# A change to a kernel

A Trainium2 kernel in Tile. Each change is traced through the code before it is run; then its result is given, and at the end why.

## The inputs

From the reference program:

~~~python
D_MODEL = 1024
BATCH = 1
SEQ = 1024
DEPTH = 2
GRID_W = 64
CTX_LEN = 256
HEAD_DIM = 64
ATTN_HEADS = (D_MODEL // 2) // HEAD_DIM
ATTN_KV_HEADS = 2
ATTN_WIDTH = ATTN_HEADS * HEAD_DIM
KV_WIDTH = ATTN_KV_HEADS * HEAD_DIM
Q_BLOCK = 128
ROPE_THETA = 10000.0
HG_DIM = 64
HG_HEADS = (D_MODEL // 4) // HG_DIM
HG_WIDTH = HG_HEADS * HG_DIM
HG_CHUNK = 64
F_MIN = 1e-30
FT_DIM = 64
FT_GROUPS = (D_MODEL // 4) // FT_DIM
FT_WIDTH = FT_GROUPS * FT_DIM
MIX_WIDTH = ATTN_WIDTH + HG_WIDTH + FT_WIDTH
PROJ_WIDTH = ATTN_WIDTH + 2 * KV_WIDTH + 5 * HG_WIDTH + FT_WIDTH
D_FF = 2816
CONV_W = 3
ALPHA = (2 * DEPTH) ** 0.25
BETA = (8 * DEPTH) ** -0.25
EPS = 1e-6
kernel_name = 'hymba_style_hgrn2_fnet_gqa_prefix_dit'
_drawn_inputs = setup_inputs
def setup_inputs(seed: int = 0) -> dict:
    key = jax.random.key(seed)
    ks = jax.random.split(key, 21)
    f32 = jnp.float32
    def nrm(k, shape, s):
        return jax.random.normal(k, shape, f32) * s
    return {
        'x': nrm(ks[0], (BATCH, SEQ, D_MODEL), 1.0),
        'c': nrm(ks[1], (BATCH, D_MODEL), 1.0),
        'ctx': nrm(ks[2], (BATCH, CTX_LEN, D_MODEL), 1.0),
        'c_ctx': nrm(ks[3], (D_MODEL,), 1.0),
        'w_ada': nrm(ks[4], (DEPTH, D_MODEL, 6 * D_MODEL), 0.5 * D_MODEL ** -0.5),
        'b_ada': nrm(ks[5], (DEPTH, 6 * D_MODEL), 0.02),
        'w_in': nrm(ks[6], (DEPTH, D_MODEL, PROJ_WIDTH), D_MODEL ** -0.5),
        'q_norm': 1.0 + nrm(ks[7], (DEPTH, HEAD_DIM), 0.02),
        'k_norm': 1.0 + nrm(ks[8], (DEPTH, HEAD_DIM), 0.02),
        'hg_lb': nrm(ks[9], (DEPTH, 2, HG_WIDTH), 0.5),
        'hg_norm': 1.0 + nrm(ks[10], (DEPTH, HG_DIM), 0.02),
        'ft_w': nrm(ks[11], (DEPTH, FT_GROUPS, FT_DIM, FT_DIM), FT_DIM ** -0.5),
        'w_out': nrm(ks[12], (DEPTH, MIX_WIDTH, D_MODEL), BETA * MIX_WIDTH ** -0.5),
        'ln1_g': 1.0 + nrm(ks[13], (DEPTH, D_MODEL), 0.02),
        'ln1_b': nrm(ks[14], (DEPTH, D_MODEL), 0.02),
        'w_up': nrm(ks[15], (DEPTH, D_MODEL, 2 * D_FF), D_MODEL ** -0.5),
        'conv_w': nrm(ks[16], (DEPTH, CONV_W, 2 * D_FF), CONV_W ** -0.5),
        'conv_b': nrm(ks[17], (DEPTH, 2 * D_FF), 0.02),
        'w_down': nrm(ks[18], (DEPTH, D_FF, D_MODEL), BETA * D_FF ** -0.5),
        'ln2_g': 1.0 + nrm(ks[19], (DEPTH, D_MODEL), 0.02),
        'ln2_b': nrm(ks[20], (DEPTH, D_MODEL), 0.02),
    }
def setup_inputs(seed=0):
    import zlib
    import numpy as np
    out = dict(_drawn_inputs(seed))
    spreads = {}
    factors = {'ctx': 8.0,
     'c_ctx': 8.0,
     'b_ada': 5.413,
     'q_norm': 8.0,
     'k_norm': 8.0,
     'hg_lb': 8.0,
     'hg_norm': 30.217,
     'conv_b': 8.0}
    for name, (base, spread) in spreads.items():
        noise = np.random.default_rng([zlib.crc32(name.encode()), seed]).standard_normal(out[name].shape)
        drawn = base * np.exp(spread * noise) if base else spread * noise
        out[name] = __import__('jax').numpy.asarray(drawn.astype(out[name].dtype))
    for name, factor in factors.items():
        out[name] = (out[name] * factor).astype(out[name].dtype)
    return out
~~~

## The kernel

This version passes the check below. Parts that the changes do not touch are left out, as marked.

~~~python
from contextlib import ExitStack, nullcontext
from itertools import chain, product
import numpy as np
import concourse.bass as bass
import concourse.tile as tile
from concourse import mybir
from concourse.masks import make_identity
from concourse._compat import with_exitstack
F32 = mybir.dt.float32
F32R = mybir.dt.float32r
I32 = mybir.dt.int32
AF = mybir.ActivationFunctionType
# ... lines 13 to 15 left out
P = 128
# ... lines 17 to 20 left out
T = CTX + SEQ
NT = T // P
NCT = CTX // P
DEPTH = 2
HD = 64
# ... lines 26 to 44 left out
C_Q, C_KV, C_HQ, C_HI, C_FF, C_FB, C_HG, C_FT = 0, 512, 768, 1024, 1280, 1536, 1792, 2048
# ... lines 46 to 72 left out
def hybrid_backbone_kernel(ctx: ExitStack, tc: tile.TileContext, A: dict, out: bass.AP):
    nc = tc.nc
    def pool(name, bufs=1, **kw):
# ... lines 76 to 88 left out
    nc.scalar.copy(identr, ident)
# ... lines 90 to 101 left out
    def w_split(src, shape, hp=None, tag="", bufs=3, eng=None, rp=None, nraw=2):
# ... lines 103 to 106 left out
        nc.scalar.copy(hi, raw)
# ... lines 108 to 153 left out
    def condition_columns(pp):
# ... lines 155 to 157 left out
        nc.scalar.activation(out=scol[:, :, 0], in_=cols["ccol"], func=AF.Silu)
        nc.scalar.activation(out=scol[:, :, 1], in_=cols["cccol"], func=AF.Silu)
    def parameter_columns(pp):
# ... lines 161 to 179 left out
        nc.scalar.activation(out=lbt, in_=lbt, func=AF.Exp)
        nc.vector.tensor_tensor(out=lb, in0=lbt[:, 0:4], in1=lbt[:, 4:8], op=ALU.add)
        nc.vector.reciprocal(out=lb, in_=lb)
        nc.vector.tensor_tensor(out=lb, in0=lb, in1=lbt[:, 4:8], op=ALU.mult)
        nc.vector.tensor_scalar(out=omlb, in0=lb, scalar1=-1.0, scalar2=1.0, op0=ALU.mult, op1=ALU.add)
# ... lines 185 to 187 left out
    def ada(l, i, u, rp, nraw, tag, bank):
        acc = psu([P, 256], "pada", bank)
        wsrc = A["w_ada"][l].rearrange("k (i g u n) -> i u k g n", i=3, g=4, u=2)
        for k in range(KD):
            _, raw = w_raw(wsrc[i, u, k * P:(k + 1) * P], (4, 256), rp, nraw, tag)
            for g in range(4):
                nc.tensor.matmul(acc[32 * g:32 * g + 32, :], lhsT=scol[:, k, :], rhs=raw[:, g, :],
# ... lines 195 to 203 left out
        nc.vector.tensor_tensor(out=row, in0=acc, in1=bias, op=ALU.add)
        dst = ada_d[l].rearrange("s (i g u n) -> i u s g n", i=3, g=4, u=2)
        for g in range(4):
            nc.sync.dma_start(out=dst[i, u, :, g, :], in_=row[32 * g:32 * g + 2, :])
# ... lines 208 to 219 left out
    def mod_cols(l, which, ln, s):
# ... lines 221 to 229 left out
        nc.vector.tensor_tensor(out=b, in0=bb, in1=a, op=ALU.mult)
        nc.vector.tensor_tensor(out=b, in0=b, in1=sh, op=ALU.add)
        nc.vector.tensor_tensor(out=a, in0=a, in1=g, op=ALU.mult)
# ... lines 233 to 239 left out
    def put_T(yt, dst, c0, pp, bufs=2, tag="u"):
        for half in range(2):
            t = transposed(yt, half, tag)
            st = pp.tile([P, 4, P], F32, tag="stT", bufs=bufs, name="stT")
            if half:
                nc.vector.tensor_copy(st, t.rearrange("p (q n) -> p q n", q=4))
            else:
                nc.scalar.copy(st, t.rearrange("p (q n) -> p q n", q=4))
            nc.sync.dma_start(
                out=dst[half * 512:(half + 1) * 512, c0:c0 + P].rearrange("(q p) n -> p q n", p=P), in_=st
            )
    def modulate(hi, lo, raw, src, cols, eng):
        a, b = cols
        nc.vector.tensor_scalar(out=raw, in0=src, scalar1=a, scalar2=b, op0=ALU.mult, op1=ALU.add)
        nc.scalar.copy(hi, raw)
# ... lines 255 to 264 left out
    BLK = [(0, CTX), (CTX, 512), (CTX + 512, 512)]
# ... lines 266 to 290 left out
    def project_xs(ww, hT, use, tiles, acc_tile, stages):
        wv = [next(ww), next(ww)]
        for i in tiles:
            b, o = blk_of(i)
            acc = acc_tile([P, 256], "pxs")
            for k in range(KD):
                w = wv[k // 4]
                mm3(acc, (hT[b][0][:, k, o:o + P], hT[b][1][:, k, o:o + P]),
                    (w[0][:, k % 4, :], w[1][:, k % 4, :]), k == 0, k == KD - 1)
            stages.push(use(i, acc))
            yield 2.7
    def project_ws(ww, hT, dst, blks, acc_tile, st, stages, block_first=False, keep=None):
        wv = {}
        for x, y in product(blks, range(2)) if block_first else product(range(2), blks):
            b, cc = (x, y) if block_first else (y, x)
            if cc not in wv:
                wv[cc] = next(ww)
            wh, wl = wv[cc]
            o, n = BLK[b]
            acc = acc_tile([P, 512], "pws")
            for k in range(KD):
                mm3(acc[:, 0:n], (wh[:, k, :], wl[:, k, :]), (hT[b][0][:, k, :], hT[b][1][:, k, :]),
# ... lines 313 to 315 left out
            t = st.tile([P, 512], F32, tag="ev", bufs=2, name="ev")
            if keep:
                keep(t[:, 0:n], acc[:, 0:n], cc)
            elif cc % 2:
                nc.vector.tensor_copy(t[:, 0:n], acc[:, 0:n])
            else:
                nc.scalar.copy(t[:, 0:n], acc[:, 0:n])
            nc.sync.dma_start(out=dst[cc, :, o:o + n], in_=t[:, 0:n])
            stages.push(None)
            yield 2.5e-3 * n
    def project_qkv(l, ww, hT, st, S, bg, tiles):
        xs_tiles = [i for i in tiles if l == 0 or i >= NCT]
        gq = st.tile([P, 2, HD], F32, name="gq")
        nc.sync.dma_start(out=gq[:, 0, :], in_=A["q_norm"][l, :].partition_broadcast(P))
        nc.sync.dma_start(out=gq[:, 1, :], in_=A["k_norm"][l, :].partition_broadcast(P))
        nc.vector.tensor_scalar(out=gq[:, 1, :], in0=gq[:, 1, :], scalar1=8.0, scalar2=None, op0=ALU.mult)
        def norm_rope(i, acc, nh, gi, tab):
            w = nh * HD
            av = acc.rearrange("p (h c) -> p h c", h=nh)
            sq = st.tile([P, 256], F32, tag="sq", bufs=1, name="sq")
            sv = sq[:, 0:w].rearrange("p (h c) -> p h c", h=nh)
            nc.scalar.activation(out=sv, in_=av, func=AF.Square)
            ss = st.tile([P, 4], F32, tag="ss", bufs=4, name="ss")
            nc.vector.tensor_reduce(out=ss[:, 0:nh], in_=sv, axis=AX.X, op=ALU.add)
            rsqrt(ss[:, 0:nh], ss[:, 0:nh], 64 * EPS)
            qa = st.tile([P, 256], F32, tag="qa", bufs=3, name="qa")
            qav = qa[:, 0:w].rearrange("p (h c) -> p h c", h=nh)
            if i < NCT:
                nc.vector.tensor_tensor(out=qav, in0=av, in1=gq[:, gi, None, :].to_broadcast([P, nh, HD]), op=ALU.mult)
            else:
                x = i - NCT
                qb = st.tile([P, 256], F32, tag="qb", bufs=2, name="qb")
                nc.vector.tensor_tensor(out=qav, in0=av, in1=tab[:, x, 0, None, :].to_broadcast([P, nh, HD]), op=ALU.mult)
                q5 = acc.rearrange("p (h a r f) -> p h a r f", h=nh, a=2, r=2)
                b5 = qb[:, 0:w].rearrange("p (h a r f) -> p h a r f", h=nh, a=2, r=2)
                s5 = tab[:, x, 1, :].rearrange("p (a r f) -> p a r f", a=2, r=2)
                for r in range(2):
                    nc.vector.tensor_tensor(
                        out=b5[:, :, :, r, :], in0=q5[:, :, :, 1 - r, :],
                        in1=s5[:, None, :, r, :].to_broadcast([P, nh, 2, 16]), op=ALU.mult)
                nc.vector.tensor_tensor(out=qa[:, 0:w], in0=qa[:, 0:w], in1=qb[:, 0:w], op=ALU.add)
            yield
            nc.vector.tensor_tensor(out=qav, in0=qav, in1=ss[:, 0:nh, None].to_broadcast([P, nh, HD]), op=ALU.mult)
            return qav
        def rope_table(gi, nm):
            tab = st.tile([P, SEQ // P, 2, HD], F32, tag="ropeg", bufs=2, name=nm)
            nc.sync.dma_start(out=tab[:, :, 0, :], in_=A["k_cos"].rearrange("(i p) c -> p i c", p=P))
            nc.sync.dma_start(out=tab[:, :, 1, :], in_=A["k_sin"].rearrange("(i p) c -> p i c", p=P))
            nc.gpsimd.tensor_tensor(
                out=tab[:, :, 0, :], in0=tab[:, :, 0, :],
                in1=gq[:, gi, None, :].to_broadcast([P, SEQ // P, HD]), op=ALU.mult)
            gv = gq[:, gi, :].rearrange("p (a r f) -> p a r f", a=2, r=2)
            tv = tab.rearrange("p i w (a r f) -> p i w a r f", a=2, r=2)
            for r in range(2):
                nc.gpsimd.tensor_tensor(
                    out=tv[:, :, 1, :, r, :], in0=tv[:, :, 1, :, r, :],
                    in1=gv[:, None, :, 1 - r, :].to_broadcast([P, SEQ // P, 2, 16]), op=ALU.mult)
            return tab
        KT, V = S["KT"], S["V"]
        ktab, qtab = rope_table(1, "ktab"), rope_table(0, "qtab")
        def started(g):
            next(g)
            return g
        def use_kv(i, acc):
            vv = acc[:, 128:256].rearrange("p (h c) -> p h c", h=2)
            nc.scalar.copy(V[:, i, :, 0, :], vv)
            nc.scalar.copy(V[:, i, :, 2, :], vv)
            nc.vector.tensor_tensor(out=V[:, i, :, 1, :], in0=vv, in1=f32(V[:, i, :, 0, :]), op=ALU.subtract)
            kr = yield from norm_rope(i, acc[:, 0:128], 2, 1, ktab)
            k3 = st.tile([P, 2, 3, HD], F32R, tag="k3", bufs=4, name="k3")
            nc.scalar.copy(k3[:, :, 0, :], kr)
            nc.vector.tensor_tensor(out=k3[:, :, 1, :], in0=kr, in1=f32(k3[:, :, 0, :]), op=ALU.subtract)
            nc.scalar.copy(k3[:, :, 2, :], kr)
            yield
            t = psu([P, 4, P], "pkt", "d")
            for h in range(2):
                for w in range(2):
                    nc.tensor.transpose(t[:, 2 * h + w, :].bitcast(F32R),
                                        in_=k3[:, h, w:w + 2, :].rearrange("p a c -> p (a c)"), identity=identr)
            nc.vector.tensor_copy(KT[:, :, i * P:(i + 1) * P], t)
        def use_q(half, i, acc):
            qr = yield from norm_rope(i, acc, 4, 0, qtab)
            s2 = st.tile([P, 4, 2, HD], F32R, tag="s2", bufs=4, name="s2")
            nc.scalar.copy(s2[:, :, 0, :], qr)
            nc.gpsimd.tensor_tensor(out=s2[:, :, 1, :], in0=qr, in1=f32(s2[:, :, 0, :]), op=ALU.subtract)
            yield
            t = psu([P, 4, P], "pqt", "d")
            for h in range(4):
                nc.tensor.transpose(t[:, h, :].bitcast(F32R), in_=s2[:, h, :, :].rearrange("p a c -> p (a c)"),
                                    identity=identr)
            qt = st.tile([P, 4, P], F32R, tag="qt", bufs=2, name="qt")
            nc.scalar.copy(qt, t)
            nc.sync.dma_start(out=S["QT"][i][:, 4 * half:4 * half + 4, :], in_=f32(qt))
        def forget(d):
            def keep(t, acc, cc):
                nc.scalar.activation(out=t, in_=acc, func=AF.Sigmoid)
                if l > 0:
                    lb, omlb = lbs
                    x = 2 * d + cc
                    nc.vector.tensor_scalar(out=t, in0=t, scalar1=omlb[:, x:x + 1], scalar2=lb[:, x:x + 1],
                                            op0=ALU.mult, op1=ALU.add)
                nc.vector.tensor_scalar(out=t, in0=t, scalar1=F_MIN, scalar2=None, op0=ALU.max)
            return keep
        def silu(t, acc, cc):
            nc.scalar.activation(out=t, in_=acc, func=AF.Sigmoid)
            nc.vector.tensor_tensor(out=t, in0=t, in1=acc, op=ALU.mult)
        stages = Stages()
        ws = lambda name, blks, keep: project_ws(ww, hT, S[name], blks, psu, st, stages, False, keep)
        xs = lambda use, tl: project_xs(ww, hT, lambda i, acc: started(use(i, acc)), tl, psu, stages)
        if l > 0:
            for _ in project_ws(ww, hT, S["hq"], (2, 1), psu, st, stages, True, silu):
                next(bg, None)
        for part in (xs(use_kv, tiles), xs(lambda i, acc: use_q(0, i, acc), xs_tiles),
                     xs(lambda i, acc: use_q(1, i, acc), xs_tiles), ws("sf", (0, 1, 2), forget(0)),
                     ws("sb", (0, 1, 2), forget(1))) + (() if l else (ws("hq", (0, 1, 2), silu),)):
            for _ in part:
                next(bg, None)
        stages.flush()
    def project_rest(l, ww, hT, st, S, psn):
        xs_tiles = range(NT) if l == 0 else range(NCT, NT)
# ... lines 436 to 449 stand in the diff
    def attention(l, S, ap, psn, finished):
        KT, V = S["KT"], S["V"]
        units = [(i, pr) for i in TILES if l == 0 or i >= NCT for pr in range(NH // 2)]
        state = {}
        def keys(i):
            return NCT if i < NCT else NT
        def score(i, pr):
            nk = keys(i)
            segs = [(s, min(512, nk * P - s)) for s in range(0, nk * P, 512)]
            ns = len(segs)
            if pr == 0:
                qt = ap.tile([P, NH, P], F32R, tag="qt", bufs=1, name="qt")
                nc.gpsimd.dma_start(out=qt, in_=S["QT"][i])
                su = ap.tile([P, NH, 3], F32, tag="su", bufs=2, name="su")
                state["q", i] = qt, su
            qt, su = state["q", i]
            kv = pr // 2
            ps2 = []
            for h in (2 * pr, 2 * pr + 1):
                mx = ap.tile([P, 4], F32, tag="mx", bufs=4, name="mx")
                sc, p = [], []
                for j, (s0, n) in enumerate(segs):
                    t = psn.tile([P, 512], F32, tag="s", bufs=3, name="ps_s")
                    with ahead("qk"):
                        nc.tensor.matmul(t[:, 0:n], lhsT=qt[:, h, :], rhs=KT[:, 2 * kv + 1, s0:s0 + n], start=True, stop=False)
                        nc.tensor.matmul(t[:, 0:n], lhsT=qt[:, h, :], rhs=KT[:, 2 * kv, s0:s0 + n], start=False, stop=True)
                    with ahead("max"):
                        nc.vector.tensor_reduce(out=mx[:, j:j + 1], in_=t[:, 0:n], axis=AX.X, op=ALU.max)
                    sc.append(t)
                with ahead("max"):
                    nc.vector.tensor_reduce(out=mx[:, 3:4], in_=mx[:, 0:ns], axis=AX.X, op=ALU.max, negate=True)
                for j, (s0, n) in enumerate(segs):
                    t = ap.tile([P, n], F32, tag=f"p{n}", bufs=P_BUFS[n], name="p")
                    with ahead("exp"):
                        nc.scalar.activation(out=t, in_=sc[j][:, 0:n], func=AF.Exp, bias=mx[:, 3:4],
                                             accum_out=su[:, h, j:j + 1])
                    p += [t[:, c:c + P] for c in range(0, n, P)]
                ps2.append(p)
                yield 0.84e-3 * nk * P
            state["p", i, pr] = ps2
            if pr == NH // 2 - 1:
                rs = ap.tile([P, NH], F32, tag="rs", bufs=2, name="rs")
                nc.vector.tensor_reduce(out=rs, in_=su[:, :, 0:ns], axis=AX.X, op=ALU.add)
                nc.vector.reciprocal(out=rs, in_=rs)
                t = psn.tile([P, 512], F32, tag="g", bufs=2, name="ps_rs")
                nc.tensor.transpose(t[0:NH, 0:P], in_=rs, identity=ident)
                rt = ap.tile([NH, P], F32, tag="rst", bufs=2, name="rst")
                nc.vector.tensor_copy(rt, t[0:NH, 0:P])
                nc.sync.dma_start(out=S["rs"][:, i * P:(i + 1) * P], in_=rt)
        def value(i, pr):
            nk = keys(i)
            kv = pr // 2
            ps2 = state.pop(("p", i, pr))
            o = psn.tile([P, 256], F32, tag="o", bufs=1, name="ps_o")
            for s2 in range(nk // 2):
                t = psn.tile([P, 2, 2, P], F32, tag="pt", bufs=2, name="ps_t")
                with ahead("pt"):
                    for ss in range(2):
                        for h in range(2):
                            nc.tensor.transpose(t[:, ss, h, :], in_=ps2[h][2 * s2 + ss], identity=ident)
                ph = ap.tile([P, 2, 256], F32R, tag="ph", bufs=2, name="ph")
                pl = ap.tile([P, 2, 256], F32R, tag="pl", bufs=2, name="pl")
                tv = t.rearrange("p s h n -> p s (h n)")
                with ahead("split"):
                    nc.scalar.copy(ph, tv)
                    nc.vector.tensor_tensor(out=pl, in0=tv, in1=f32(ph), op=ALU.subtract)
                with ahead("pv"):
                    for ss in range(2):
                        s = 2 * s2 + ss
                        nc.tensor.matmul(o, lhsT=V[:, s, kv, 1:3, :].rearrange("p a c -> p (a c)"), rhs=pl[:, ss, :],
                                         start=(s == 0), stop=False)
                        nc.tensor.matmul(o, lhsT=V[:, s, kv, 0:2, :].rearrange("p a c -> p (a c)"), rhs=ph[:, ss, :],
                                         start=False, stop=(s == nk - 1))
                yield 0.88
            oa = ap.tile([HD, 256], F32, tag="oa", bufs=1, name="oa")
            ob = ap.tile([HD, 256], F32, tag="ob", bufs=2, name="ob")
            nc.scalar.copy(oa, o[64:128, :])
            nc.vector.tensor_tensor(out=ob, in0=o[0:64, :], in1=oa, op=ALU.add)
            nc.sync.dma_start(
                out=S["mixA"][pr * P:(pr + 1) * P, i * P:(i + 1) * P].rearrange("(h v) n -> v h n", v=HD),
# ... lines 530 to 567 left out
    def fourier(l, S, fp, psn, stream):
# ... lines 569 to 595 left out
        for i in range(2):
            f = fp.tile([P, SEQ], F32, tag="f", bufs=2, name="f")
            nc.sync.dma_start(out=f[:, 0:n], in_=S["ft"][i, :, off:off + n])
# ... lines 599 to 609 left out
            nc.vector.tensor_scalar(out=altc[:, i, 2:3], in0=altc[:, i, 2:3], scalar1=fe[:, h:h + 1], scalar2=nrm,
                                    op0=ALU.add, op1=ALU.mult)
            for e, src in ((0, fe), (1, fo)):
# ... lines 613 to 616 left out
                nc.scalar.copy(at[:, 0:nk, e, i * P:(i + 1) * P], t[:, 0:h].rearrange("p (k c) -> p k c", c=P))
# ... lines 618 to 626 left out
        for e, c in ((0, "ct"), (1, "st")):
# ... lines 628 to 630 left out
        for i in range(2):
# ... lines 632 to 636 left out
            nc.scalar.copy(qs[:, 0:h], q[:, 0:h])
# ... lines 638 to 647 left out
            nc.sync.dma_start(out=S["mixF"][i * P:(i + 1) * P, off:off + n], in_=res[:, i, 0:n])
            yield 2.0
    def recurrence(l, S, gp2, gp, psum):
# ... lines 651 to 658 left out
        nc.vector.tensor_scalar(out=ghg, in0=ghg, scalar1=8.0, scalar2=None, op0=ALU.mult)
# ... lines 660 to 663 left out
        stz = [[gp2.tile([P, 2, P], F32, name=f"st{d}{b}") for b in range(2)] for d in range(2)]
# ... lines 665 to 675 left out
        def advance(st, first, tot, u, i):
            nst = stz[st][i % 2]
            old = stz[st][(i + 1) % 2]
            for c in range(2):
                for r in range(2):
# ... lines 681 to 683 left out
                    else:
                        nc.vector.scalar_tensor_tensor(out=nst[b, c, b], in0=old[b, c, b], scalar=tot[b, c:c + 1],
                                                       in1=u(c, r), op0=ALU.mult, op1=ALU.add)
# ... lines 687 to 689 left out
        def load_gates(b):
# ... lines 691 to 693 left out
            for d, t in ((0, sgc[:, 0]), (1, sgc[:, 1]), ("q", qc)):
                if t is not None:
                    nc.sync.dma_start(out=t[:, :, 0:n],
                                      in_=S["hq" if d == "q" else ("sf", "sb")[d]][:, :, o:o + n].rearrange("c p n -> p c n"))
            gates[b] = sgc, qc
        def pair_steps(i):
# ... lines 700 to 704 left out
            nc.sync.dma_start(out=vt, in_=S["hv"][i:i + 2].rearrange("i p c -> p i c"))
            q = qc[:, :, o:o + 2 * P] if need_o else None
            W = gp.tile([P, 4, 2, 2 * P], F32, tag="W", bufs=2, name="W")
            nc.vector.tensor_scalar(out=W[:, 2:4], in0=sg, scalar1=-1.0, scalar2=1.0, op0=ALU.mult, op1=ALU.add)
            tv = sg.rearrange("p d c (b r) -> p d c b r", r=2)
            if need_o:
                kc = gp.tile([P, 2, 2 * P], F32, tag="kc", bufs=2, name="kc")
                nc.gpsimd.tensor_tensor(out=kc, in0=W[:, 2], in1=W[:, 3], op=ALU.add)
                for d in range(2):
                    nc.gpsimd.tensor_tensor(out=W[:, d], in0=q, in1=sg[:, d], op=ALU.mult)
# ... lines 715 to 717 left out
                for e, t in enumerate(scores(lambda p, c, o: kc[p, c, o:o + 32], 32, lambda p, c, o: q[p, c, o:o + 32])):
                    nc.scalar.copy(near[:, e], t)
                yield 0.6
            for v in range(NLEV):
# ... lines 722 to 724 left out
                if need_o:
                    if h < 32:
                        kc = gp.tile([P, 2, 2 * P], F32, tag="kc", bufs=2, name="kc")
                        k5 = kc.rearrange("p c (b r h) -> p c b r h", r=2, h=h)
                        for r in range(2):
                            nc.scalar.copy(k5[:, :, :, r, :], W5[:, 2 + r, :, :, r, :])
# ... lines 731 to 740 left out
                    for e, t in enumerate(ts):
                        if h < 32:
                            nc.vector.copy_predicated(
                                out=near[:, e].rearrange("p x c n -> p (x c) n"),
                                mask=mask[:, v, None, :].to_broadcast([P, 4, 32]), data=t.rearrange("p x c n -> p (x c) n"))
                        elif h == 32:
                            nc.scalar.copy(next_[:, e], t)
                        else:
                            for b in (0, 64):
                                nc.scalar.copy(at[b:b + 64, e, :, :, 64 - b:128 - b], t[b:b + 64])
                    if h == 32:
                        for b in range(0, P, 32):
                            for src, o in ((near, b), (next_, b ^ 32)):
                                nc.vector.tensor_copy(at[b:b + 32, :, :, :, o:o + 32], src[b:b + 32])
                    yield 0.6
                for (w, side, d) in ((0, 1, 0), (1, 0, 1), (3, 1, 1), (2, 0, 0)):
                    if w < 2 and not need_o:
                        continue
                    eng = nc.vector if w == 0 else nc.gpsimd
                    w5 = W5[:, w, :, :, side, :]
                    eng.tensor_tensor(out=w5, in0=w5, in1=tv[:, d, :, :, 1 - side, None].to_broadcast([P, 2, nb, h]), op=ALU.mult)
                tot = gp.tile([P, 2, 2, P], F32, tag="tot", bufs=3, name="tot")
                nc.vector.tensor_tensor(out=tot[:, :, :, 0:nb], in0=tv[:, :, :, :, 0], in1=tv[:, :, :, :, 1], op=ALU.mult)
                if nb > 2:
                    tv = tot[:, :, :, 0:nb].rearrange("p d c (b r) -> p d c b r", r=2)
                yield 0.2
            if need_o:
                nc.scalar.copy(a2all[:, :, i * P:(i + 2) * P], W[:, 1])
            for x in range(2):
                xs = slice(x * P, (x + 1) * P)
                t = pg([P, 4, P], "pkt")
                for d in range(2):
                    for c in range(2):
                        nc.tensor.transpose(t[:, 2 * d + c, :], in_=W[:, 2 + d, c, xs], identity=ident)
                kt = gp.tile([P, 4, P], F32, tag="kt", bufs=1, name="kt")
                nc.scalar.copy(kt, t)
                yield 0.6
                if need_o:
                    t = pg([P, HG, HD], "po")
                    st = stf[0]
                    for c in range(2):
                        if st is not None:
                            nc.tensor.matmul(t[:, 2 * c:2 * c + 2, :], lhsT=W[:, 0, c, xs], rhs=st[:, c, :],
                                             start=True, stop=False)
                        for e in range(2):
                            hh = 2 * c + e
                            nc.tensor.matmul(t[:, hh, :], lhsT=at[:, e, x, c, :], rhs=vt[:, x, hh * HD:(hh + 1) * HD],
                                             start=(st is None), stop=(st is None or e == 1))
                    nc.scalar.copy(opart[:, i + x, :], t.rearrange("p h c -> p (h c)"))
                t = pg([P, 2, 2, P], "pu2")
                for d in range(2):
                    for c in range(2):
                        nc.tensor.matmul(t[:, d, c, :], lhsT=kt[:, 2 * d + c, :], rhs=vt[:, x, c * P:(c + 1) * P],
                                         start=True, stop=True)
                stf[0] = advance(0, stf[0] is None, tot[:, 0, :, x], lambda c, r: t[64 * r:64 * r + 64, 0, c, 64 * r:64 * r + 64],
                                 i + x)
                for r in range(2):
                    pb = slice(64 * r, 64 * r + 64)
                    nc.scalar.copy(ub[pb, i + x], t[pb, 1, :, pb])
                nc.vector.tensor_copy(totb[:, i + x, :], tot[:, 1, :, x])
                yield 2.1
        waiting = list(range(0, NT, 2))
        live = []
        while live or waiting:
            if waiting and (not live or len(live) < 2 and live[-1][1] >= HG_STAGGER):
                i = waiting.pop(0)
                if blk_of(i)[0] not in gates:
                    load_gates(blk_of(i)[0])
                live.append([pair_steps(i), 0.0])
            for g in list(live):
                c = next(g[0], None)
                if c is None:
                    live.remove(g)
                else:
                    g[1] += c
                    yield c
        stb = [None, 0]
        def back_head(i):
            gt = None
            if l == 0 or i >= NCT:
# ... lines 821 to 827 stand in the diff
                        nc.tensor.matmul(t[:, 2 * c:2 * c + 2, :], lhsT=a2all[:, c, i * P:(i + 1) * P], rhs=stb[0][:, c, :],
                                         start=True, stop=True)
                    nc.vector.tensor_tensor(out=opart[:, i, :], in0=opart[:, i, :], in1=t.rearrange("p h c -> p (h c)"), op=ALU.add)
            stb[0] = advance(1, stb[0] is None, totb[:, i, :], lambda c, r: ub[64 * r:64 * r + 64, i, c, :], stb[1])
            stb[1] += 1
            if gt is not None:
                ov = opart[:, i, :].rearrange("p (h c) -> p h c", h=HG)
                sq = gp2.tile([P, HG, HD], F32, tag="sq", bufs=2, name="sq")
                nc.scalar.activation(out=sq, in_=ov, func=AF.Square)
                ss = gp2.tile([P, HG], F32, tag="ss", bufs=2, name="ss")
                nc.vector.tensor_reduce(out=ss, in_=sq, axis=AX.X, op=ALU.add)
                rsqrt(ss, ss, 64 * EPS)
                for hh in range(HG):
                    nc.vector.scalar_tensor_tensor(out=ov[:, hh, :], in0=ov[:, hh, :], scalar=ss[:, hh:hh + 1], in1=ghg,
                                                   op0=ALU.mult, op1=ALU.mult)
                nc.gpsimd.tensor_tensor(out=gt, in0=gt, in1=opart[:, i, :], op=ALU.mult)
            return gt
        def back_tail(gt, hi, lo):
            t = pg([P, 2, P], "pr")
            for c in range(2):
                nc.tensor.transpose(t[:, c, :], in_=gt[:, c * P:(c + 1) * P], identity=ident)
            nc.scalar.copy(hi, t)
            nc.vector.tensor_tensor(out=lo, in0=t, in1=f32(hi), op=ALU.subtract)
        S["back"] = back_head, back_tail
    def bcast_row(pp, src, nm, tag, scale=None):
        t = pp.tile([P, D], F32, tag=tag, bufs=1, name=nm)
        nc.sync.dma_start(out=t, in_=src.partition_broadcast(P))
        if scale is not None:
            nc.scalar.mul(t, t, scale)
        return t
    def post_half(pp, r, acc, half, g, bufs=2):
        sl = slice(half * 512, half * 512 + 512)
        tmp = pp.tile([P, 512], F32, tag="tmp", bufs=bufs, name="tmp")
        nc.vector.tensor_tensor(out=tmp, in0=acc, in1=g[:, sl], op=ALU.mult)
        nc.vector.tensor_tensor(out=r[:, sl], in0=r[:, sl], in1=tmp, op=ALU.add)
    def load_resid(pp, src, ga, ba, bufs=4, after=None, engs=None):
        r = pp.tile([P, D], F32, tag="r", bufs=bufs, name="r")
        if after is not None:
            nc.scalar.copy(r[:, 0:1], after)
        nc.sync.dma_start(out=r, in_=src)
        if ga is None:
            nc.scalar.mul(r, r, ALPHA)
        else:
            e0, e1 = engs or (nc.gpsimd, nc.gpsimd)
            e0.tensor_tensor(out=r, in0=r, in1=ga, op=ALU.mult)
            e1.tensor_tensor(out=r, in0=r, in1=ba, op=ALU.add)
        return r
    def run(steps):
        for _ in steps:
            pass
    def normalise(pp, r, bn=None):
        run(normalise_steps(pp, r, bn))
    def normalise_steps(pp, r, bn=None, after=None):
        if bn is None:
            bn = pp.tile([P, 2, 6], F32, tag="bn", bufs=3, name="bn")
            for half in range(2):
                nc.vector.bn_stats(out=bn[:, half, :], in_=r[:, half * 512:half * 512 + 512])
        mv = pp.tile([P, 2], F32, tag="mv", bufs=3, name="mv")
        nc.vector.bn_aggr(out=mv, in_=bn.rearrange("p a b -> p (a b)"))
        rstd = pp.tile([P, 1], F32, tag="rstd", bufs=3, name="rstd")
        rsqrt(rstd, mv[:, 1:2], EPS)
        yield
        nb = pp.tile([P, 1], F32, tag="nb", bufs=3, name="nb")
        if after is not None:
            nc.scalar.copy(nb, after())
        nc.vector.tensor_scalar(out=nb, in0=mv[:, 0:1], scalar1=rstd, scalar2=-1.0, op0=ALU.mult, op1=ALU.mult)
        nc.scalar.activation(out=r, in_=r, func=AF.Identity, scale=rstd, bias=nb)
    def out_tile(l, i, S, pa, late, wo, src, y1, yT):
        cs = slice(i * P, (i + 1) * P)
        head, tail = S["back"]
        gt = head(i)
        if src is None:
            return
        mr = pa.tile([P, 6, P], F32, tag="mr", bufs=2, name="mr")
        nc.sync.dma_start(out=mr[:, 4:6, :], in_=S["mixF"][:, cs].rearrange("(k p) n -> p k n", p=P))
        nc.sync.dma_start(out=mr[:, 0:4, :], in_=S["mixA"][:, cs].rearrange("(k p) n -> p k n", p=P))
        rb = pa.tile([P, 4, P], F32, tag="rb", bufs=1, name="rb")
        rsrc = S["rs"].rearrange("(k e) n -> e k n", e=2)
        for e in range(2):
            nc.sync.dma_start(out=rb[64 * e:64 * e + 64], in_=rsrc[e][:, cs].partition_broadcast(64))
        nc.vector.tensor_tensor(out=mr[:, 0:4, :], in0=mr[:, 0:4, :], in1=rb, op=ALU.mult)
        mh = pa.tile([P, KD, P], F32R, tag="mh", bufs=2, name="mh")
        ml = pa.tile([P, KD, P], F32R, tag="ml", bufs=2, name="ml")
        nc.scalar.copy(mh[:, 0:6, :], mr)
        nc.vector.tensor_tensor(out=ml[:, 0:6, :], in0=mr, in1=f32(mh[:, 0:6, :]), op=ALU.subtract)
        yield
        tail(gt, mh[:, 6:8, :], ml[:, 6:8, :])
# ... lines 915 to 959 left out
    def conv(l, j, part, o, u):
        n = o.shape[-1]
        c = part * NJ + j
        nc.scalar.activation(out=o, in_=u[:, 1:1 + n], func=AF.Identity,
                             scale=convw[l][1][:, c:c + 1], bias=convb[l][:, c:c + 1])
        for tap in (0, 2):
            nc.vector.scalar_tensor_tensor(out=o, in0=u[:, tap:tap + n], scalar=convw[l][tap][:, c:c + 1], in1=o,
                                           op0=ALU.mult, op1=ALU.add)
    def ffn_up(l, blk, fp, h, w, deferred):
        n = blk[4]
        actr = fp.tile([P, NJ, n], F32, tag="actr", bufs=1, name="actr")
        for j in range(NJ):
# ... lines 972 to 977 left out
            nc.scalar.activation(out=cv[1], in_=cv[1], func=AF.Silu)
            nc.vector.tensor_tensor(out=actr[:, j, :], in0=cv[0], in1=cv[1], op=ALU.mult)
        return actr
    HALF = SEQ // 2
    def h_pair(hp, nm):
        return tuple(hp.tile([P, 4, HALF], F32R, name=nm + x) for x in "hl")
    def load_quarter(rp, yT, t0, k, cols, tag, bufs, eng=None):
# ... lines 985 to 987 left out
        if eng is nc.scalar:
            nc.scalar.activation(out=r, in_=r, func=AF.Identity, scale=a, bias=b)
        else:
            nc.vector.tensor_scalar(out=r, in0=r, scalar1=a, scalar2=b, op0=ALU.mult, op1=ALU.add)
        return r
    def split_to(pair, k, src, eng):
        hi, lo = (t[:, k, :] for t in pair)
        nc.scalar.copy(hi, src)
# ... lines 996 to 1014 left out
    def up_product(w, b, bank):
        acc = psu([P, HALF], "pu", bank)
        for k in range(4):
            mm3(acc, tuple(t[:, k, :] for t in w), tuple(t[:, k, :] for t in b), k == 0, k == 3)
        return acc
    def up_early(l, j, h, rp, tag, parked):
# ... lines 1021 to 1023 left out
        nc.scalar.copy(p1, up_product(wa, h["B11"], "u"))
# ... lines 1025 to 1028 left out
    def up_weights(l, fp):
# ... lines 1030 to 1045 left out
        def splits(todo):
            for n, (j, nm) in enumerate(todo):
# ... lines 1048 to 1053 left out
                nc.scalar.copy(hi, src)
# ... lines 1055 to 1058 left out
    def up_all(l, fp, todo, ws, h, parked, act, bg):
# ... lines 1060 to 1065 left out
        def add(o, x, y, op=ALU.add):
            nc.vector.tensor_tensor(out=o, in0=x, in1=y, op=op)
        def gate(j):
            for t0 in (HALF, 0):
                cv = []
                for part in (1, 0):
                    o = fp.tile([P, HALF], F32, tag=f"cv{part}", bufs=2, name=f"cv{part}")
                    conv(l, j, part, o, U[part][:, t0:t0 + HALF + 2])
                    if part:
                        nc.scalar.activation(out=o, in_=o, func=AF.Silu)
                    cv.append(o)
                nc.vector.tensor_tensor(out=cv[1], in0=cv[1], in1=cv[0], op=ALU.mult)
                nc.sync.dma_start(out=act[j, :, t0:t0 + HALF], in_=cv[1])
        for j, a, b in todo:
# ... lines 1080 to 1092 left out
            if a == "A11":
                nc.scalar.copy(p1, t)
            for o, dst, x, y, op, after in sums:
                if o not in got and all(n in got for n in (x, y) + after):
                    add(dst, got[x], got[y], op)
                    got[o] = dst
# ... lines 1099 to 1102 left out
            if a == ORDER[-1][0]:
                if j < NJ - 1:
                    gate(j)
        return lambda: gate(NJ - 1)
# ... lines 1107 to 1110 left out
    def down_operands(l, f1, f2, f3, act):
# ... lines 1112 to 1152 left out
        def split(pool_a, tag, bufs, src, eng):
            hi, lo = (pool_a.tile([P, 1024], F32R, tag=t + tag, bufs=bufs, name=t)[:, 0:src.shape[-1]] for t in ("whi", "wlo"))
            nc.scalar.copy(hi, src)
# ... lines 1156 to 1162 left out
    def down_all(l, fp, fa, ops, ready, y1, rows, finish, deferred, halfway):
# ... lines 1164 to 1166 left out
        def add(o, x, y, op=ALU.add):
# ... lines 1168 to 1172 left out
        def post(i, cs, eng, direct=False):
            for half, c in enumerate(cs):
                if c is not None:
# ... lines 1176 to 1179 left out
                    eng.tensor_tensor(out=o, in0=c, in1=rows()[2][:, sl], op=ALU.mult)
# ... lines 1181 to 1183 left out
        def combine(p, m, c):
            later, earlier = NCT + 4 + m, NCT + m
            if p == "P1":
                nc.scalar.copy(p1[m], c)
# ... lines 1188 to 1251 left out
    def ffn_down(l, blk, fp, fx, act, w, y1, rows, finish):
# ... lines 1253 to 1258 left out
        for half in range(2):
            accs = [psu([P, 512], "pd", "d") for _ in range(nt)]
            tail = []
            for j2 in range(NJ // 2):
                wd = w(A["w_down"][l, j2 * 256:(j2 + 1) * 256, half * 512:half * 512 + 512].rearrange(
                    "(k p) c -> p k c", p=P), (2, 512))
                for jj in range(2):
# ... lines 1266 to 1268 left out
                    nc.scalar.copy(ah, act(j))
# ... lines 1270 to 1291 left out
    def first_tiles(hT, mcols, pp):
        for i in range(NT):
# ... lines 1294 to 1298 left out
            for half in range(2):
                t = transposed(xt, half)
                for q in range(4):
                    k = 4 * half + q
                    v = t[:, q * P:(q + 1) * P]
                    if half:
                        nc.scalar.activation(out=raw[:, k, :], in_=v, func=AF.Identity, scale=a[:, k:k + 1], bias=c[:, k:k + 1])
                    else:
                        nc.vector.tensor_scalar(out=raw[:, k, :], in0=v, scalar1=a[:, k:k + 1], scalar2=c[:, k:k + 1],
                                                op0=ALU.mult, op1=ALU.add)
            hi, lo = (t[:, :, o:o + P] for t in hT[b])
            nc.scalar.copy(hi, raw)
# ... lines 1311 to 1322 left out
    for l in range(DEPTH):
        last = l == DEPTH - 1
        streams = (0, 1) if l == 0 else (0,)
        S = {
            "hq": scratch(f"hq{l}", [2, P, T]), "sf": scratch(f"sf{l}", [2, P, T]), "sb": scratch(f"sb{l}", [2, P, T]),
            "ft": scratch(f"ft{l}", [2, P, T]), "hv": scratch(f"hv{l}", [NT, P, 256]), "gate": scratch(f"gate{l}", [NT, P, 256]),
# ... lines 1329 to 1332 left out
        ww = w_stream((hqu if l else []) + [u for c0 in (C_KV, C_Q, C_Q + 256) for u in xs_units(l, c0)] + ws_units(l, C_FF)
# ... lines 1334 to 1337 left out
        hTp = hs.enter_context(pool(f"hT{l}", side=side_a))
        att_s = ExitStack()
        kvp = att_s.enter_context(pool(f"kv{l}", side=side_b))
        S["KT"] = kvp.tile([P, 4, T], F32R, name="KT")
        S["V"] = kvp.tile([P, NT, 2, 3, HD], F32R, name="V")
        with pool(f"p1a{l}", side=side_a) as st:
            if l == 0:
                hT = [hT_tiles(hTp, b) for b in range(len(BLK))]
                bg = chain(first_tiles(hT, mcols, st), ada_all(0, [(i, u) for i in (1, 2) for u in range(2)], st, 4, "araw"))
                for _ in range(NCT + 1):
                    next(bg)
            else:
                hT = [hT_tiles(hTp, 0), hT_tiles(hTp, 1), hT2]
                bg = groups(2, chain(*(load_hT(hT[b], st, xT, b, mcols[1 if b == 0 else 0]) for b in (1, 0))))
            project_qkv(l, ww, hT, st, S, bg, list(range(NT)) if l == 0 else X1T + X0T + CT)
# ... lines 1353 to 1359 left out
        att = attention(l, S, ap, psn, finished)
        att_total = 8 * 32.0 + (24.0 if l == 0 else 0.0)
        with pool(f"p1b{l}", side=side_a) as st:
            interleave(att, project_rest(l, ww, hT, st, S, psn), att_total * P1_SHARE, 131.0 if l == 0 else 95.0, SIDE["p1"])
# ... lines 1364 to 1375 left out
        with pool(f"ftp{l}", side=side_a) as fp:
            for g in streams:
                interleave(att, fourier(l, S, fp, psn, g), att_total * FT_SHARE, 24.0, SIDE["ft"])
# ... lines 1379 to 1383 left out
        rec = recurrence(l, S, gp2, gp, psum)
# ... lines 1385 to 1388 left out
        gens = [out_tile(l, i, S, p3a, late, wo, resid(i) if l == 0 or i >= NCT else None, y1, yT) for i in TILES]
# ... lines 1390 to 1466 left out
        with pool(f"ffw{l}", side=side_a) as fw, pool(f"ffn{l}", side=side_a) as fp:
# ... lines 1468 to 1478 left out
            def finish(i, r, bn, after=None):
# ... lines 1480 to 1484 left out
                def scale_and_store():
                    for eng, sl in ((nc.gpsimd, slice(0, 384)), (nc.vector, slice(384, D))):
                        eng.tensor_tensor(out=r[:, sl], in0=r[:, sl], in1=row["go"][:, sl], op=ALU.mult)
# ... lines 1488 to 1495 left out
            xs, hs2 = ExitStack(), ExitStack()
            f3.append(xs.enter_context(pool(f"dn3{l}", side=side_a)))
            blk = (1, 0, CTX, 0, CTX)
            hc = []
            def halfway():
                xs.close()
# ... lines 1502 to 1540 left out
~~~

## The check

Each version is built for the chip and then run in the instruction-level simulator with its race detector on. The run must end, and the outputs must be finite and agree with the reference within bounds. A version can fail by a data race, a semaphore race, a deadlock, NaN or inf, wrong values, a read of memory that it has not written, or a refusal by the build. The simulator fills memory that was never written with NaN and refuses most reads of bytes that still belong to an earlier tile. Tile gives a tile its slot at its first write; tiles of one tag take their slots in the order in which the code first writes them, while other ready work may be reordered; a deadlock over slots is found when the kernel is built. The race detector takes semaphore waits and drains, with what follows from them, as order. Queue order serves between TensorE's matmuls and transposes, except in the row-tile case below; on another engine it does not order a compute instruction's write after an earlier compute instruction's read, whatever the distance. It also counts as data races, when nothing orders them, two engines on one PSUM bank and 32-partition quadrant, reads included; two matmuls from different row tiles of one tiling mode into one bank and quadrant; and two Pool instructions in which different Q7 cores both read or both write the same 16 partitions, the cores being counted from each operand's start partition. A wait on an engine's compute instruction covers its earlier compute instructions. Most reads of SBUF or PSUM bytes last written under another tensor's name are refused, padding included.

## Change 1, to the kernel above

~~~diff
--- before.py
+++ after.py
@@ -436,14 +436,20 @@
         stages = Stages()
         def acc_tile(shape, nm):
             return psn.tile(shape, F32, tag="g", bufs=2, name=nm)
-        def keep(dst):
+        def keep(dst, silu):
             def use(i, acc):
-                t = st.tile([P, 512], F32, tag="ev", bufs=2, name="ev")
-                nc.scalar.copy(t[:, 0:256], acc)
-                nc.sync.dma_start(out=dst[i], in_=t[:, 0:256])
+                t = st.tile([P, 512], F32, tag="ev", bufs=2, name="ev")[:, 0:256]
+                if silu:
+                    nc.scalar.activation(out=t, in_=acc, func=AF.Exp, scale=-1.0)
+                    nc.vector.tensor_scalar(out=t, in0=t, scalar1=1.0, scalar2=None, op0=ALU.add)
+                    nc.vector.reciprocal(out=t, in_=t)
+                    nc.vector.tensor_tensor(out=t, in0=t, in1=acc, op=ALU.mult)
+                else:
+                    nc.scalar.copy(t, acc)
+                nc.sync.dma_start(out=dst[i], in_=t)
             return use
         ws = lambda name, blks: project_ws(ww, hT, S[name], blks, acc_tile, st, stages)
-        xs = lambda name, tiles: project_xs(ww, hT, keep(S[name]), tiles, acc_tile, stages)
+        xs = lambda name, tiles: project_xs(ww, hT, keep(S[name], name == "gate"), tiles, acc_tile, stages)
         yield from xs("gate", xs_tiles)
         yield from xs("hv", range(NT))
         yield from ws("ft", (0, 1, 2) if l == 0 else (1, 2))
@@ -821,7 +827,6 @@
                 gt = gp2.tile([P, 256], F32, tag="gt", bufs=3, name="gt")
                 nc.scalar.copy(gt[:, 0:1], opart[:, NT - 1, 0:1])
                 nc.sync.dma_start(out=gt, in_=S["gate"][i])
-                nc.scalar.activation(out=gt, in_=gt, func=AF.Silu)
                 if stb[0] is not None:
                     t = pg([P, HG, HD], "pob")
                     for c in range(2):
~~~

### Trace

1. The hunks, in order.
- Hunk 1, `keep` in `project_rest`: takes a flag `silu`. `t` becomes the view `[:, 0:256]` of the `ev` tile (pool `st` = `p1b{l}`, bufs 2, shape unchanged). With the flag set, `nc.scalar.copy` gives way to one ScalarE `Exp` and three VectorE instructions on `t`; the last reads `acc` (PSUM pool `psn`, tag `g`, bufs 2). The DMA to `dst[i]` is the same bytes.
- Hunk 1, `xs`: passes `name == "gate"`, so only `S["gate"]` takes the new branch.
- Hunk 2, `back_head`: the `Silu` on `gt` (pool `gp2`, tag `gt`, bufs 3) is removed.

2. Is the function applied exactly once? The new lines give `t = exp(-acc)`, then `1 + t`, then `1/t`, then `t * acc`: acc / (1 + e^-acc), which is silu(acc). `S["gate"][i]` is written for `xs_tiles`: NT = 1280/128 = 10 and NCT = 2, so i = 0..9 in layer 0 and 2..9 in layer 1. The only printed reader is `nc.sync.dma_start(out=gt, in_=S["gate"][i])` under `if l == 0 or i >= NCT`, the same tiles. `xs("hv", range(NT))` has the flag false and keeps the plain copy. Once on write, none on read.

3. Operand legality. The `activation` reads PSUM fp32 and writes SBUF, with an immediate `scale=-1.0`. `tensor_scalar` and `reciprocal` are SBUF to SBUF in place with identical patterns, not a partial overlap. `tensor_tensor(out=t, in0=t, in1=acc)` has one PSUM input; the Trainium skill ("PSUM — Partial Sum Buffer") allows a VectorE instruction at most one tensor input from PSUM. With one SBUF input, the hang of two SBUF inputs in different quadrants cannot arise. All operands are [128, 256] from partition 0.

4. Is anything unwritten read? The `Exp` writes all 256 columns of `t` first, which is also the write that takes the slot. Every later reader, the DMA included, uses the same view; columns 256..511 are untouched. `acc` is written whole by the eight `mm3` calls, k = 0..7, before `use(i, acc)`.

5. PSUM bank with two readers. `acc` is 256 × 4 B = 1 KiB, padded to one bank. ScalarE reads it in the `Exp`, VectorE in the last multiply; overlapping reads would count as a race. The chain is `Exp` writes `t`, `tensor_scalar` reads `t` (a cross-engine wait on the completion of `Exp`), `reciprocal`, multiply. The multiply thus follows that wait. The next TensorE write into the bank needs the release of `acc`, which depends on all accessors, now the multiply too.

6. Slots, run by hand for layer 0. Trip i = 0 takes one `g` slot and one `ev` slot; i = 1 takes the second of each, unless attention's `ps_rs` (also tag `g`) comes between. Trip i = 2 needs the `g` slot of i = 0, freed by multiply 0, and the `ev` slot of i = 0, freed by DMA 0. Multiply 0 needs only its own `t` and `acc`. Trip 5 and trip 9 repeat the pattern, and `hv` tile 0 reuses the slot of gate tile 8. Can `ps_rs` close a cycle? Its transpose needs a `g` slot and `rs`; its release needs `tensor_copy(rt, ...)` on VectorE. Each `use` is emitted whole before the `yield`, so in code order every release precedes the allocation that needs it. No tile gains a reader emitted later than its successor's first write. No new tile, so space is unchanged.

7. Hunk 2, the waits that go. The `Silu` waited on the DMA into `gt`, and `nc.gpsimd.tensor_tensor(out=gt, in0=gt, in1=opart[:, i, :], ...)` waited on the `Silu`. That GpSimd multiply reads `gt`, so Tile now makes it wait on the DMA directly. `nc.scalar.copy(gt[:, 0:1], ...)` still precedes the DMA as a write-after-write. One Pool instruction touches each `gt`, from partition 0, as does its `opart` operand. ScalarE's next instruction, `Square`, reads `opart`, tracked on its own tile.

8. Can `exp(-acc)` overflow? fp32 overflows past ln(3.4e38) = 88.7, so `acc` below -88.7 is needed. The gate input is `hT`, the modulated rows, against `w_in` of standard deviation 1/32 over 1024 terms, so `acc` has a standard deviation equal to the row's rms.
- Modulation for the context: `c_ctx` has standard deviation 8. `scol` holds silu(c_ctx), close to relu, mean square about 64/2 = 32, rms 5.66. `w_ada` has standard deviation 0.5/32, so shift and scale have 5.66 × 32 × 0.5/32 = 2.83; `b_ada` adds 0.108, negligible.
- Context rows in layer 0: `ctx` has standard deviation 8. `first_tiles` takes `transposed(xt, half)`, then `scalar1=a`, `scalar2=c`, then the split; no normalisation stands in the printed lines. Lines 1294 to 1298, which load `xt`, and 221 to 229, which form `a`, are left out. With a = 1 + scale, rms(a) = sqrt(1 + 8) = 3.0, and the row rms is sqrt(64 × 9 + 8) = 24.2. With a = scale alone it is 22.8.
- Threshold: 88.7/24.2 = 3.67 standard deviations, lower tail about 1.2e-4. Tiles 0 and 1 of layer 0 hold 2 × 128 × 256 = 65,536 gate values, about 8 below the threshold. At 22.8 the tail at 3.89 is 5e-5, about 3 values.
- Latent rows: silu(c) has rms about 0.6, scale about 0.32, row rms about 1.1. No overflow there, and layer 1 skips the context tiles.

So `t` very probably holds +inf after the `Exp` for i = 0 or 1 in layer 0. The removed `Silu` never formed that intermediate in a tile.

9. Where does the inf go? 1 + inf = inf, `reciprocal` gives 0, and 0 × acc with finite acc gives -0.0, against a true value of about -90 × e^-90, effectively zero. The DMA carries finite values and the outputs agree. The inf lives in `t` across two instructions: written by `Exp`, read and rewritten by `tensor_scalar`, read by `reciprocal`. The failure kinds include inf on the way; whether the simulator stops on an inf in an intermediate tile, the Trainium skill does not say. The other printed `Exp` calls have bounded arguments (scores minus their maximum, and `lbt`, made from `hg_lb` with standard deviation 4).

10. Accuracy elsewhere. The skill ("ScalarE: Activation LUTs") gives exp a budget of 400 ULP, about 5e-5 relative at most, and the sigmoid form does not amplify it.

11. Weighing. Ordering, slots, legality and the formula all close on printed lines. The one fault is the overflow of step 8: independent of schedule, expected several times in the layer-0 context tiles, and met early, in the first two gate trips. It is cancelled before DRAM, so the version passes if only outputs are tested for finiteness. The forecast is a stop on inf in `ev`, with a pass as the close alternative.

Verdict before the run: it produces NaN or inf (chance of passing: 40 in 100).

### Result

The version produced NaN or inf.

~~~text
NonfiniteError: dt.float32@pxs_3061_set:[[256, 128], [1, 256]]_acted has 3 nonfinite elements, 0.0091552734375%
~~~

## Trying a fix

Step 8 found this fault: `_acted` on the [256, 128] by [1, 256] pattern of `pxs_3061` is the `Exp` result read from `acc`. Its 3 nonfinite elements are 0.0091552734375% of 32,768. The exponent needs a bound before `Exp`; the other printed `Exp` arguments are bounded.

~~~diff
--- before.py
+++ after.py
@@ -441,5 +441,6 @@
                 t = st.tile([P, 512], F32, tag="ev", bufs=2, name="ev")[:, 0:256]
                 if silu:
-                    nc.scalar.activation(out=t, in_=acc, func=AF.Exp, scale=-1.0)
+                    nc.vector.tensor_scalar(out=t, in0=acc, scalar1=-80.0, scalar2=None, op0=ALU.max)
+                    nc.scalar.activation(out=t, in_=t, func=AF.Exp, scale=-1.0)
                     nc.vector.tensor_scalar(out=t, in0=t, scalar1=1.0, scalar2=None, op0=ALU.add)
                     nc.vector.reciprocal(out=t, in_=t)
~~~

The `Exp` argument is at most 80, so its result stays near 5.5e34 and the reciprocal near 1.8e-35, both normal fp32. The last multiply still uses the true `acc`, so clamped values change by a negligible amount. `acc` is now read by VectorE alone, and no tile or slot is added. The remaining risk is a second fault hidden so far, in the later gate trips or in `back_head`. Chance of passing: 88 in 100.

The patched version passed the check.

The run confirms that the clamp removes the inf; the patched version was not run on a chip. This cures the fault and keeps the `Exp` form. It adds one VectorE instruction per gate tile, and the `Exp` waits on it. Two wordings need correcting: "stays near 5.5e34" is only the upper bound, and "bounded" for `lbt`, here as in step 9, rests on the standard deviation of 4 of `hg_lb`: the printed lines set no bound on `lbt`.

## Why change 1 failed

The deciding rule comes from the message, under the check's "NaN or inf": a nonfinite value in an activation's result stops the run, although `reciprocal` would follow and cancel it. Before the change, the removed `Silu` met the same values, but its own result stays finite.

In IEEE arithmetic the failing lines would end in -0.0 (not run). What the chip's VectorE reciprocal returns for inf is not settled here, so harm on a chip is open.

The trace in hindsight. Step 8 decided it, and its arithmetic holds: about 8 values in 65,536, or 4 per tile, against the 3 reported. It rested on left-out lines, the load of `xt` and the forming of `a`, and said so. The count fits unnormalised context rows but does not separate a = 1 + scale (4 per tile) from a = scale (about 1.6). The message gives neither the row tile nor the layer, so a context tile of layer 0 is likely, not shown.

One wording of step 9 was not the check's: it says that the failure kinds include inf on the way, but the check lists only "NaN or inf". The result settles that doubt of steps 9 and 11: the simulator stopped on an inf in an intermediate, by the name `_acted` likely at the `Exp` itself. The patched version passed, so no second fault was hidden behind this one.

To carry over. When a `Silu` or `Sigmoid` activation is rewritten as `Exp`, add and reciprocal, work out the spread of the argument for each input stream, scaled ones included, and compare its tail with 88.7. An inf in an activation's result stops the simulator even where a later instruction would cancel it.
